# A change to a kernel

A Trainium2 kernel in raw Bass. Each change is traced through the code before it is run; then its result is given, and at the end why.

## The inputs

From the reference program:

~~~python
D_MODEL = 1024
BATCH = 1
SEQ = 256
DEPTH = 2
CHUNK = 64
Q_BLOCK = 128
ROPE_THETA = 10000.0
EPS = 1e-6
HG_HEADS = 4
HG_DIM = 128
HG_WIDTH = HG_HEADS * HG_DIM
AT_HEADS = 8
AT_KV_HEADS = 2
AT_DIM = 64
AT_WIDTH = AT_HEADS * AT_DIM
KV_WIDTH = AT_KV_HEADS * AT_DIM
IDX_HEADS = 4
IDX_DIM = 64
TOPK_MAX = 256
EVEN_IN = 4 * HG_WIDTH + AT_WIDTH + 2 * KV_WIDTH + IDX_HEADS * IDX_DIM + IDX_DIM + IDX_HEADS
MIX_WIDTH = HG_WIDTH + AT_WIDTH
SSM_INNER = 2 * D_MODEL
SSM_HEAD_DIM = 64
SSM_HEADS = SSM_INNER // SSM_HEAD_DIM
SSM_GROUPS = 4
SSM_STATE = 128
SSM_CONV = 4
SSM_CONV_CH = SSM_INNER + 2 * SSM_GROUPS * SSM_STATE
ODD_IN = SSM_INNER + SSM_CONV_CH + SSM_HEADS
MOE_GROUPS = 4
MOE_PER_GROUP = 8
MOE_EXPERTS = MOE_GROUPS * MOE_PER_GROUP
MOE_TOPK = 2
MOE_FF = 512
N_EVEN = (DEPTH + 1) // 2
N_ODD = DEPTH // 2
kernel_name = "hybrid_hgrn2_dsa_mamba2_hmoe"
~~~

The reference program's inputs, by name, type and shape:

~~~text
x: float32 [1, 256, 1024]
mix_norm: float32 [2, 1024]
ffn_norm: float32 [2, 1024]
ev_w_in: float32 [1, 1024, 3140]
hg_lb_logits: float32 [2, 512]
hg_out_norm: float32 [1, 512]
at_q_norm: float32 [1, 64]
at_k_norm: float32 [1, 64]
ev_w_out: float32 [1, 1024, 1024]
od_w_in: float32 [1, 1024, 5152]
od_conv_w: float32 [1, 4, 3072]
od_conv_b: float32 [1, 3072]
od_dt_bias: float32 [1, 32]
od_A_log: float32 [1, 32]
od_D: float32 [1, 32]
od_out_norm: float32 [1, 2048]
od_w_out: float32 [1, 2048, 1024]
moe_wg: float32 [2, 1024, 4]
moe_bg: float32 [2, 4]
moe_we: float32 [2, 1024, 32]
moe_be: float32 [2, 32]
moe_w1: float32 [2, 32, 1024, 512]
moe_w3: float32 [2, 32, 1024, 512]
moe_w2: float32 [2, 32, 512, 1024]
~~~

## The kernel

This version passes the check below. Parts that the changes do not touch are left out, as marked.

~~~python
import numpy as np
D, S, P = 1024, 256, 128
KT = D // P
NT = S // P
RING, EXTRA = 7, 5
SWDGE_BYTES = 512
UNIT = 4096
EPS = 1e-6
NEG = -1.0e30
GONE = -3.0e38
MARK = 3.0e38
HG = 4
TOPK = 64
EXPERTS, GROUP, CAP, FF = 32, 4, 32, 512
NGROUPS = EXPERTS // GROUP
ROUNDS = S // CAP
MIX_UNITS = (9, 15)
UPS, QUARTERS = 2 * GROUP, 4
# ... lines 19 to 25 stand in the diff
         [0, 1, 2, RING, RING + 1, RING + 2, 3, 4, RING + 4, 5, 6, RING + 3])
FIRST = [[PLACES[l].index(place) for place in FREED[l]] for l in range(2)]
C_ID, C_STRICT, C_IOTA, C_THR = 0, 128, 256, 512
C_KEEP = 520
C_ADM, C_CS, C_END = 520, 1032, 1160
V_MIX, V_FFN, V_HG, V_LB, V_OD, V_CB, V_CW = 0, 16, 32, 36, 44, 60, 84
S_VEC, S_FG, S_WR, S_BR, S_QK, S_DT, S_DSK, S_END = 0, 180, 196, 772, 844, 972, 980, 1012
E_Q, E_F, E_I, E_G, E_AQ, E_AK, E_AV, E_IQ, E_IK = 0, 512, 1024, 1536, 2048, 2560, 2688, 2816, 3072
BATCHES = [(0, list(range(8))), (1, [0, 1, 4, 5]), (1, [2, 3, 6, 7])]
PE_ORDER = [("half", (5, 0)), ("level", 0), ("half", (5, 1)), ("level", 1), ("turned", 0), ("level", 2), ("score", 0), ("half", (6, 0)),
            ("turn", 0), ("level", 3), ("value", 0), ("score", 1), ("half", (6, 1)), ("turn", 1), ("level", 4), ("value", 1), ("score", 2),
            ("level", 5), ("level", 6), ("turn", 2), ("level", 7), ("value", 2), ("level", 8)]
DVE_ORDER = [("keys", 0), ("keys", 1), ("norms", 0), ("query", 0), ("mix", 1), ("mix", 2), ("level", 0), ("rope", 0), ("rope", 1),
             ("level", 1), ("mix", 3), ("level", 2), ("mix", 4), ("score", 0), ("level", 3), ("mix", 5), ("value", 0), ("score", 1),
             ("level", 4), ("mix", 6), ("value", 1), ("score", 2), ("level", 5), ("mix", 7), ("level", 6), ("mix", 8), ("level", 7),
             ("value", 2), ("level", 8), ("sum", 0)]
ACT_ORDER = [("level", 1), ("level", 2), ("queries", 0), ("half", (5, 0)), ("level", 3), ("level", 4), ("half", (5, 1)), ("turned", 0),
             ("level", 5), ("score", 0), ("level", 6), ("half", (6, 0)), ("turn", 0), ("score", 1), ("level", 7), ("half", (6, 1)),
             ("turn", 1), ("score", 2), ("level", 8), ("turn", 2), ("gate", 0)]
LEVEL_BANK = (0, 0, 0, 0, 0, 0, 2, 0, 2)
OUT_BLOCKS = [[1, 0], [0, 1, 2, 3]]
EVEN = [(E_IQ, 324), (E_F, 512), (E_AK, 256), (E_AQ, 512), (E_Q, 512), (E_I, 512), (E_G, 512)]
ODD = [(4096, 512), (5120, 32), (4608, 512)] + [(2048 + 512 * u, 512) for u in range(4)] + \
      [(512 * u, 512) for u in range(4)]
INS = (len(EVEN), len(ODD))
WORDS = [[KT * n for _, n in cols] + [UNIT] * (MIX_UNITS[i] - len(cols)) for i, cols in enumerate((EVEN, ODD))]
PROJ = [0, 2] + [3 + g for g in range(4)] + [7 + g for g in range(4)]
PROJ_PAIRS = ((0, 1), (2, 3))
HT_BANK = (4, 4, 0)
HT_SQ = (0, 2, 9)
HT_NEW = (0, 0, 22)
SSD_AT = [(4, 1), (4, 3), (5, 1), (5, 3), (6, 0), (6, 2), (6, 3), (7, 0), (7, 2), (7, 3), (8, 0), (8, 2), (8, 3), (9, 0), (9, 2), (9, 3)]
def conv_col(c):
    return 16 + c if c < 8 else c - 8
def slot_of(layer, unit):
    return (unit + MIX_UNITS[0] * layer) % RING
def build(nc, A, out):
    import concourse.bass as bass
    from concourse import mybir
    from contextlib import ExitStack
    f32, i32 = mybir.dt.float32, mybir.dt.int32
    ALU, ACT, AX = mybir.AluOpType, mybir.ActivationFunctionType, mybir.AxisListType
    ctx = ExitStack()
    with ctx:
        def sb(name, shape, dt=f32, c=ctx):
            return c.enter_context(nc.sbuf_tensor(name, shape, dt))
        def sem(name):
            return ctx.enter_context(nc.semaphore(name))
        class Chain:
            def __init__(self, eng, s, base=0):
                self.eng, self.s, self.base, self.n = eng, s, base, 0
            def put(self, ins):
                self.n += 1
                ins.then_inc(self.s, 1)
            def wait(self):
                self.eng.wait_ge(self.s, self.base + self.n)
            def link(self, ins):
                self.put(ins)
                self.wait()
        ring = sb("ring", [P, RING, UNIT])
        con = sb("con", [P, C_KEEP])
        extra34 = sb("extra34", [P, 2 * UNIT])
        extra3, extra4 = extra34[:, 0:UNIT], extra34[:, UNIT:2 * UNIT]
# ... lines 89 to 93 left out
        hT = sb("hT", [P, KT, S])
        small = sb("small", [P, S_END])
# ... lines 96 to 103 left out
        vT = small[:, S_VEC:S_VEC + 180]
        fg = small[:, S_FG:S_FG + 16].rearrange("p (l k) -> p l k", l=2)
        wr = small[:, S_WR:S_WR + 576].rearrange("p (l k n) -> p l k n", l=2, k=KT)
        br = small[:, S_BR:S_BR + 72].rearrange("p (l n) -> p l n", l=2)
        qkn = small[:, S_QK:S_QK + 128].rearrange("p (a d) -> p a d", a=2)
        dts = small[:, S_DT:S_DT + 8]
        dsk = small[:, S_DSK:S_DSK + 32]
# ... lines 111 to 115 left out
        with ExitStack() as c:
# ... lines 117 to 119 left out
            tt_ = sb("tt_", [P, 8, S], c=c)
            av = sb("av", [P, NT, P], c=c)
            iw = sb("iw", [P, NT, 4], c=c)
            sc = sb("sc", [P, NT, S], c=c)
# ... lines 124 to 143 left out
        with ExitStack() as c:
            xsT = sb("xsT", [P, 16, S], c=c)
            xd0 = sb("xd0", [P, 2048], c=c)
            xd = (xd0, extra3[:, 2048:4096])
            zz = sb("zz", [P, 8, S], c=c)
# ... lines 149 to 151 left out
            h2 = sb("h2", [P, KT, S], c=c)
            every = (hT[:, 4:8, :], sb("every", [P, 4, S], c=c)[:, :, :])
            bs = sb("bs", [P, 2, S], c=c)
            cumT = sb("cumT", [P, S], c=c)
            dtT = sb("dtT", [P, S], c=c)
# ... lines 157 to 164 left out
        lw = xn[:, :, :].rearrange("p a d -> p (a d)")[:, 0:384 * NL].rearrange("p (n t) -> p n t", n=NL)
        def yT(g, k):
            return xd[k // 2][:, 512 * g + 256 * (k % 2):512 * g + 256 * (k % 2) + 256]
        with ExitStack() as c:
            extra1 = sb("extra1", [P, UNIT], c=c)
            xT = sb("xT", [P, KT, P], c=c)
            gates_ = sb("gates_", [P, 1024], c=c)
            extra20 = sb("extra20", [P, 2 * UNIT], c=c)
            rr = sb("rr", [P, 16], c=c)
        extra2, extra0 = extra20[:, 0:UNIT], extra20[:, UNIT:2 * UNIT]
        pgT = gates_[:, 0:256].rearrange("p (t n) -> p t n", t=NT)
        heT = gates_[:, 256:768].rearrange("p (e n) -> p e n", e=GROUP)
        ys = xT[:, :, :].rearrange("p k s -> p (k s)")
        rest = hT[:, 4:8, :].rearrange("p k s -> p (k s)")
        pg = rest[:, 0:256].rearrange("p (t e c) -> p t e c", t=NT, e=GROUP)
        sel = rest[:, 256:512].rearrange("p (e c) -> p e c", e=8)
        sg, he = rest[:, 512:640], rest[:, 640:768]
        kept = rest[:, 896:1024].rearrange("p (a t e) -> p a t e", a=2, t=NT)
        early = gates_[:, :]
        def place(c0, *shape):
            n = int(np.prod(shape))
            names = "abc"[0:len(shape)]
            spec = "p (" + " ".join(names) + ") -> p " + " ".join(names)
            return early[:, c0:c0 + n].rearrange(spec, **dict(zip(names, shape)))
        lg, gp, gr = place(0, NT, 36), place(72, NT, 16), place(104, NT, 16)
        ep, er = place(136, NT, 40), place(216, NT, 40)
        m8, arg, g4 = place(296, 4, NT, 8), place(360, NT, 36), place(432, NT, 4)
        chosen = place(440, 2, NT, 32)
        in_con = sem("in_con")
        cu_in = [sem(f"cu_in{b}") for b in range(2)]
        sums = nc.dram_tensor("sums", [8, 4 * S], f32).ap()
        in_first, in_second, in_unit, in_small, in_x, ones_ok = (sem(n) for n in ("in_first", "in_second", "in_unit", "in_small", "in_x", "ones_ok"))
        full = [[sem(f"full{l}_{s}") for s in range(RING + EXTRA)] for l in range(2)]
        mixed = [sem("mixed0")]
        used = [sem(f"used{l}") for l in range(2)]
        rw_ok, xn_ok, hT_ps, hT_v, hT_a = (sem(n) for n in ("rw_ok", "xn_ok", "hT_ps", "hT_v", "hT_a"))
        sq_ok, rms_ok = sem("sq_ok"), sem("rms_ok")
        x_new, wr_ok = sem("x_new"), sem("wr_ok")
        dch, ach = sem("dch"), sem("ach")
        e_out, e_dve, e_half, half_ps, sg_ok = sem("e_out"), sem("e_dve"), sem("e_half"), sem("half_ps"), sem("sg_ok")
        rs_ps = sem("rs_ps")
        rot_ok, rot_ps, rot_t = sem("rot_ok"), sem("rot_ps"), sem("rot_t")
        ix_ps, ix_rel, ix_ok, gate_in, gate_fn = sem("ix_ps"), sem("ix_rel"), sem("ix_ok"), sem("gate_in"), sem("gate_fn")
        ql_ps, at_max, at_exp, at_tps, at_t, pv_ps, at_o = (sem(n) for n in
            ("ql_ps", "at_max", "at_exp", "at_tps", "at_t", "pv_ps", "at_o"))
        kb_ok = sem("kb_ok")
        ex_in, ex_out, lv_x, lv_ps, lv_ok = sem("ex_in"), sem("ex_out"), sem("lv_x"), sem("lv_ps"), sem("lv_ok")
        ov_ok, ho_ps, gg_ok, on_ok = sem("ov_ok"), sem("ho_ps"), sem("gg_ok"), sem("on_ok")
        mo_ps, mo_acc, mo_t = [sem("mo_ps")], [sem("mo_acc")], [sem("mo_t")]
        dt_ps, dt_b, dt_fn, dt_ok, dn_ps, dn_ok = (sem(n) for n in ("dt_ps", "dt_b", "dt_fn", "dt_ok", "dn_ps", "dn_ok"))
        h2_ps, h2_raw, h2_ok, dg_ok, rb_ps, rb_ok = (sem(n) for n in ("h2_ps", "h2_raw", "h2_ok", "dg_ok", "rb_ps", "rb_ok"))
        pr_ps, tap_ok, bs_ok, cv_ok, act_ok, xs_ps, xs_ok, z_ok = (sem(n) for n in
            ("pr_ps", "tap_ok", "bs_ok", "cv_ok", "act_ok", "xs_ps", "xs_ok", "z_ok"))
        cb_ps, cb_ok, cu_out, lx_ok, le_ok, lm_ok, yy_ps, yy_ok = (sem(n) for n in
            ("cb_ps", "cb_ok", "cu_out", "lx_ok", "le_ok", "lm_ok", "yy_ps", "yy_ok"))
        gt_ok, sq_in, yt_ok, sa_ps, sa_ok, sb_ps, sb_ok, o_ps, al_ex = (sem(n) for n in
            ("gt_ok", "sq_in", "yt_ok", "sa_ps", "sa_ok", "sb_ps", "sb_ok", "o_ps", "al_ex"))
        rt_ps, rt_in, rt_ex, rt_sel, rk_ps, rt_ok, lg_ok, ga_ok, fold, acc = (sem(n) for n in
            ("rt_ps", "rt_in", "rt_ex", "rt_sel", "rk_ps", "rt_ok", "lg_ok", "ga_ok", "fold", "acc"))
# ... lines 224 to 230 stand in the diff
                return mixed[0], unit + 1
            if unit == 1:
                return dt_ps, 1
            if unit >= 11:
                return o_ps, 2 * (unit - 11) + 2
            return pr_ps, 4 * PROJ.index(unit) + 4
        def wslot(layer, unit, n):
            return ring[:, slot_of(layer, unit), 0:(UNIT // 512 if n <= 512 else 4) * n].rearrange("p (k n) -> p k n", n=n)
        def full_at(layer, unit):
            return 16 * (unit // RING + 1)
        def moe_slot(layer, u):
            place = PLACES[layer][u]
            return place if place >= RING else slot_of(layer, MIX_UNITS[layer] + place)
        def moe_memory(layer, u):
            slot = moe_slot(layer, u)
            return (extra0, extra1, extra2, extra3, extra4)[slot - RING][:, :] if slot >= RING else ring[:, slot, :]
        def pair_memory(layer, pair):
            slot = moe_slot(layer, 2 * pair)
            if slot >= RING:
                return (extra20 if slot == RING + 2 else extra34)[:, :]
            return ring[:, slot:slot + 2, :].rearrange("p s c -> p (s c)")
        def moe_full(layer, u):
            slot = moe_slot(layer, u)
            return 16 * (sum(slot_of(layer, v) == slot for v in range(MIX_UNITS[layer])) + 1)
        block = ctx.enter_context(nc.Block())
        @block.sync
        def _(sp):
            def mix_unit(layer, unit):
                src = (evin, odin)[layer][unit] if unit < INS[layer] else (evout, odout)[layer][unit - INS[layer]]
# ... lines 260 to 272 stand in the diff
            sp.dma_start(hT[:, 0:4, :], A["x_cols"][:, 0:4, :]).then_inc(in_first, 16)
            sp.dma_start(ring[:, slot_of(0, 0), 0:cut], evin[0][:, 0:cut]).then_inc(in_unit, 16)
            sp.dma_start(hT[:, 4:8, :], A["x_cols"][:, 4:8, :]).then_inc(in_second, 16)
            sp.dma_start(ring[:, slot_of(0, 0), cut:2 * cut], evin[0][:, cut:2 * cut]).then_inc(full[0][slot_of(0, 0)], 16)
            mix_unit(0, 1)
            for t in range(NT):
                sp.dma_start(x[:, t, :], A["x"][0, P * t:P * t + P, :]).then_inc(in_x, 16)
            sp.dma_start(con[:, :], A["con"][:, 0:C_KEEP]).then_inc(in_con, 16)
            sp.dma_start(extra4[:, 3072:3072 + C_END - C_KEEP], A["con"][:, C_KEEP:C_END]).then_inc(in_con, 16)
            sp.dma_start(lvl[:, :, :], A["lvl"]).then_inc(in_con, 16)
            sp.dma_start(small[:, S_FG:S_END], A["small"][:, S_FG:S_END]).then_inc(in_small, 16)
            for layer in range(2):
                for v in range(2 - 2 * layer, MIX_UNITS[layer]):
                    if v >= RING:
                        sp.wait_ge(*emptied(layer, v - RING))
                    elif layer == 1:
                        sp.wait_ge(used[0], last_step * STEP_UNITS + PLACES[0].index(v) + 1)
                    mix_unit(layer, v)
                for u in FIRST[layer]:
                    place = PLACES[layer][u]
                    if place < RING - 1:
                        sp.wait_ge(*emptied(layer, MIX_UNITS[layer] - RING + place))
                    elif place == RING - 1:
                        sp.wait_ge(*((mo_acc[0], NT), (o_ps, 8))[layer])
                    elif place == RING + 3:
                        sp.wait_ge(xn_ok, 2 * layer + 2)
                        sp.wait_ge(fold, layer + 1)
                    else:
                        if layer == 0:
                            sp.wait_ge(mo_t[0], 2)
                        if layer == 1 and place == RING:
                            sp.wait_ge(pr_ps, 40)
                        sp.wait_ge(*(((on_ok, 1),) * EXTRA, ((lm_ok, SSM_H), (sq_in, 16), (sa_ps, SSM_G), None, (lm_ok, SSM_H)))[layer][place - RING])
                    moe_unit(layer, u, 0)
                for u in range(STEP_UNITS):
                    sp.wait_ge(used[layer], u + 1)
                    moe_unit(layer, u, 1)
# ... lines 310 to 316 stand in the diff
                        sp.wait_ge(used[layer], i * STEP_UNITS + u + 1)
                        moe_unit(layer, u, (i + 1) % NGROUPS)
            for c0, c1, q in ((0, 512, 1), (512, 768, 2), (768, 1024, 3)):
                for t in range(NT):
                    sp.wait_ge(x_new, 26 + 2 * (q - 1) + t + 1)
                    sp.dma_start(out[0, P * t:P * t + P, c0:c1], x[:, t, c0:c1]).then_inc(stored, 16)
            sp.wait_ge(stored, 16 * 3 * NT)
        @block.tensor
        def _(pe):
            mm, tr = nc.tensor.matmul, nc.tensor.transpose
            def turnover(b, n):
                for _ in range(n):
                    mm(bank[b][:, :], warm[:, 0:P], warm, start=True, stop=True)
            def loaded(layer, unit):
                pe.wait_ge(full[layer][slot_of(layer, unit)], full_at(layer, unit))
            def raw_rows(n, t, h):
                pe.wait_ge(x_new, HT_NEW[n] + 2 * t + h + 1)
                for k in range(4 * h, 4 * h + 4):
                    last = tr(bank[HT_BANK[n] + 2 * t + h][:, P * (k % 4):P * (k % 4) + P], x[:, t, P * k:P * k + P], ident)
                last.then_inc(hT_ps, 1)
            def rows_half(unit, t, b):
                n = EVEN[unit][1]
                w = wslot(0, unit, n)
                for k in range(KT):
                    last = mm(bank[b][:, 0:n], hT[:, k, P * t:P * t + P], w[:, k, :], start=(k == 0), stop=(k == KT - 1))
                return last
            def cols_half(unit, c2, b):
                w = wslot(0, unit, 512)
                for c in (2 * c2, 2 * c2 + 1):
                    for k in range(KT):
                        last = mm(bank[b][:, 256 * (c % 2):256 * (c % 2) + 256], w[:, k, P * c:P * c + P],
                                  hT[:, k, :], start=(k == 0), stop=(k == KT - 1))
                return last
            def head_transposes(pairs):
                for s_ in pairs:
                    for t in range(NT):
                        last = tr(bank[4 + s_ // 2][:, 256 * (s_ % 2) + P * t:256 * (s_ % 2) + P * t + P],
                                  rb[:, t, 2 * s_:2 * s_ + 2, :].rearrange("p h d -> p (h d)"), ident)
                    if s_ % 2 or s_ == 4:
                        last.then_inc(rot_ps, 1)
            pe.wait_ge(ones_ok, 1)
            turnover(7, 13)
            n0 = EVEN[0][1]
            for half_ in range(2):
                if half_:
                    loaded(0, 0)
                else:
                    pe.wait_ge(in_unit, 16)
                for t in range(NT):
                    for k in range(4 * half_, 4 * half_ + 4):
                        if t == 0:
                            pe.wait_ge((hT_v, hT_a)[half_], k % 4 + 1)
                        last = mm(bank[t][:, 0:n0], hT[:, k, P * t:P * t + P], wslot(0, 0, n0)[:, k, :], start=(k == 0), stop=(k == KT - 1))
            last.then_inc(mixed[0], 1)
            loaded(0, 1)
            cols_half(1, 0, 2)
            pe.wait_ge(rw_ok, 3)
            for t in range(NT):
                last = mm(bank[5][:, P * t:P * t + P], ones[:, 0:P], dg0[:, t, :], start=True, stop=True)
# ... lines 376 to 473 left out
            def out_transposes(u, src):
                for b in (2 * u, 2 * u + 1):
                    for i in range(2):
                        for t in range(NT):
                            k = 2 * (b % 2) + i
                            last = tr(bank[4 + b][:, 256 * i + P * t:256 * i + P * t + P], src[:, t, P * k:P * k + P], ident)
# ... lines 480 to 493 left out
                        last.then_inc(mo_acc[0], 1)
                if not u and 1 in rows and 3 in ks:
                    last.then_inc(mixed[0], 1)
            pe.wait_ge(at_o, 3)
            out_transposes(0, ao)
            hgrn_sum(0)
            pe.wait_ge(ov_ok, 1)
            out_product(0, (0,))
            pe.wait_ge(ov_ok, 2)
            out_product(0, (1,), (0, 1))
            pe.wait_ge(on_ok, 1)
            out_transposes(1, xn)
            out_product(0, (1,), (2, 3))
            out_product(1)
            def next_rows(q):
                for t in range(NT):
                    pe.wait_ge(x_new, 4 + 2 * max(q - 1, 0) + t + 1)
                    for k in (2 * q, 2 * q + 1):
                        last = tr(bank[4 + q][:, 256 * (k % 2) + P * t:256 * (k % 2) + P * t + P], x[:, t, P * k:P * k + P], ident)
                last.then_inc(h2_ps, 1)
            def moe(layer, n):
                m = M[layer]
                def router(t, h):
                    pe.wait_ge((hT_v, hT_a)[h], 2 + 2 * n + t + 1)
                    for k in range(4 * h, 4 * h + 4):
                        last = mm(bank[4][:, 36 * t:36 * t + 36], hT[:, k, P * t:P * t + P], wr[:, layer, k, :], start=(k == 0), stop=(k == KT - 1))
                    if t and h:
                        last.then_inc(rt_ps, 1)
                pe.wait_ge(wr_ok, 1)
                router(0, 0)
                raw_rows(n, 1, 0)
                router(0, 1)
                raw_rows(n, 1, 1)
                router(1, 0)
                router(1, 1)
                def keep_x(a):
                    return mm(bank[a][:, :], ident, x[:, a // 2, 512 * (a % 2):512 * (a % 2) + 512], start=True, stop=False)
                for a in range(4):
                    last = keep_x(a)
                last.then_inc(fold, 1)
                pe.wait_ge(rt_sel, layer + 1)
                for t in range(NT):
                    for s_ in range(t + 1):
                        last = mm(bank[5][:, 32 * t:32 * t + 32], strict if s_ == t else ones[:, 0:P], chosen[:, 0, s_, :], start=(s_ == 0), stop=(s_ == t))
                last.then_inc(rk_ps, 1)
                for s_ in range(NT):
                    last = mm(bank[4][:, 64:96], ones[:, 0:P], chosen[:, 0, s_, :], start=(s_ == 0), stop=(s_ == NT - 1))
                last.then_inc(rk_ps, 1)
                pe.wait_ge(xn_ok, 2 * n)
                def step(i, end, begin=False):
                    def gather(b, k0, n):
                        for k in range(k0, k0 + n):
                            for t in range(NT):
                                last = mm(bank[b][:, P * (k - k0):P * (k - k0) + P], xn[:, t, P * k:P * k + P],
                                          sel[:, 4 * t:4 * t + 4, :].rearrange("p e c -> p (e c)"), start=(t == 0), stop=(t == NT - 1))
                        last.then_inc(m["ga_ps"], 1)
                    def gates():
                        pe.wait_ge(m["pg_ok"], i + 1)
                        for t in range(NT):
# ... lines 553 to 559 stand in the diff
                    def rows_ready(part):
                        pe.wait_ge(m["xt_ok"], part + 1 if begin else i * 2 + 3 + part)
                    def up(e, part, ks=range(4)):
                        u = 2 * e + part
                        landed(u)
                        w = moe_memory(layer, u).rearrange("p (w k f) -> p k w f", k=4, w=2)
                        for k in ks:
                            for j in range(4):
                                last = mm(bank[4 + e % 2][32 * j:32 * j + 32, 0:256], xT[:, 4 * part + k, CAP * e:CAP * e + CAP],
                                          w[:, k, :, 256 * (j // 2) + j % 2:256 * (j // 2) + 256:2], start=(part == 0 and k == 0), stop=(part == 1 and k == 3))
                        if 3 in ks:
                            last.then_inc(used[layer], 1)
                    def turn(e):
                        pe.wait_ge(m["he_ok"], i * 4 + e + 1)
                        tr(bank[7][:, 0:P], he, ident).then_inc(m["ht_ps"], 1)
                    def down(q):
                        u = UPS + q
                        landed(u)
                        if q == 0:
                            pe.wait_ge(m["pt_ok"], i + 1)
                            pe.wait_ge(m["ht_ok"], i * 4 + 4)
                        w = moe_memory(layer, u).rearrange("p (e j n) -> p e j n", e=GROUP, j=4)
                        for j in range(4):
                            for e in range(GROUP):
                                last = mm(bank[6 + q % 2][32 * e:32 * e + 32, 256 * (q // 2):256 * (q // 2) + 256], heT[:, e, CAP * j:CAP * j + CAP],
                                          w[:, e, j, :], start=(j == 0), stop=(j == 3))
                        last.then_inc(used[layer], 1)
                    def scatter(q):
                        last_quarter = end and q == 3
                        if last_quarter:
                            pe.wait_ge(x_new, (6, 28)[layer])
                        pe.wait_ge(m[("yv_ok", "ya_ok")[q % 2]], i * 2 + q // 2 + 1)
                        for t in range(NT):
                            o = bank[2 * t][:, 0:256] if last_quarter else bank[2 * t + q // 2][:, 256 * (q % 2):256 * (q % 2) + 256]
                            last = mm(o, pgT[:, t, :], ys[:, 256 * q:256 * q + 256], start=last_quarter, stop=end and q > 0)
                            if end and q:
                                last.then_inc(acc, 1)
                    pe.wait_ge(m["s_ok"], i + 1)
                    if begin:
                        gather(6, 0, 2)
                        gather(7, 2, 2)
                        rows_ready(0)
                        up(0, 0, (0, 1))
                        rows_ready(1)
                        up(0, 0, (2, 3))
                        gather(6, 4, 2)
                        gather(7, 6, 2)
                        rows_ready(2)
                        up(0, 1, (0, 1))
                        rows_ready(3)
                        up(0, 1, (2, 3))
                        gates()
                    else:
                        gather(6, 0, 4)
                        gather(7, 4, 4)
                        rows_ready(0)
                        gates()
                        up(0, 0)
                        rows_ready(1)
# ... lines 619 to 646 left out
                last_step = pe.value_load(rounds[0:1, 2 + layer:3 + layer], min_val=NGROUPS - 1, max_val=ROUNDS * NGROUPS - 1)
# ... lines 648 to 651 left out
            def proj_tile(u, q):
                w = wslot(1, PROJ[u], 512)
                if q == 0:
                    loaded(1, PROJ[u])
                    if u == 1:
                        pe.wait_ge(h2_ok, KT)
# ... lines 658 to 663 left out
                for k in range(KT):
                    if u == 0 and q == 0:
                        pe.wait_ge(h2_raw, k + 1)
                    last = mm(o, w[:, k, P * q:P * q + P], (h2 if u else hT)[:, k, :], start=(k == 0), stop=(k == KT - 1))
# ... lines 668 to 673 left out
            def dt_product():
                loaded(1, 1)
                w = wslot(1, 1, 32)
                for k in range(KT):
                    for q in range(4):
                        last = mm(bank[6][32 * q:32 * q + 32, 0:S], w[:, k, :], hT[:, k, :], start=(k == 0), stop=(k == KT - 1))
# ... lines 680 to 686 left out
            def cb_product(g):
# ... lines 688 to 690 left out
                elif g:
# ... lines 692 to 694 left out
                mm(bank[7][:, 0:S], bT[:, g, 0:P], cT[:, g, :], start=True, stop=True)
                mm(bank[7][:, S:S + P], bT[:, g, P:S], cT[:, g, P:S], start=True, stop=True).then_inc(cb_ps, 1)
# ... lines 697 to 705 left out
            def y_pair(p):
# ... lines 707 to 710 left out
                for s_ in range(NT):
                    for w in range(2):
                        h, l_ = 2 * p + w, lw[:, (2 * p + w) % NL, :]
                        last = mm(bank[6][64 * w:64 * w + 64, P * s_:S], xd[s_][:, 64 * h:64 * h + 64],
                                  l_[:, S * s_:S + P * s_], start=(s_ == 0), stop=(s_ == 1))
                last.then_inc(yy_ps, 1)
            def square_rows(g):
# ... lines 718 to 720 left out
                elif g:
# ... lines 722 to 724 left out
                for q in range(4):
                    last = mm(bank[7][32 * q:32 * q + 32, 0:S], ones[:, 0:32], zz[:, 4 * (g % 2) + q, :], start=True, stop=True)
                last.then_inc(sa_ps, 1)
            def square_sums(groups):
                pe.wait_ge(sa_ok, groups[-1] + 1)
                for g in groups:
                    for t in range(NT):
                        last = mm(bank[7][:, S + 2 * g + t:S + 2 * g + t + 1], sq_row[:, g % 3, P * t:P * t + P], part32[:, :], start=True, stop=True)
                last.then_inc(sb_ps, 1)
            def out_tile(g, t, ks):
                w = wslot(1, 11 + g, 1024)
                if ks[0] == 0:
# ... lines 737 to 741 left out
                    elif g == 1 and t == 0:
                        pe.wait_ge(lx_ok, SSM_H)
                    elif g == 1:
# ... lines 745 to 791 left out
        def _(act):
# ... lines 793 to 796 left out
            for k in range(4, KT):
# ... lines 798 to 875 left out
            def moe(layer, n):
# ... lines 877 to 893 left out
                def step(i):
                    act.wait_ge(m["pt_ps"], i + 1)
                    fn(pgT[:, :, :], bank[6][:, 0:S].rearrange("p (t n) -> p t n", t=NT), ACT.Copy).then_inc(m["pt_ok"], 1)
                    for e in range(GROUP):
                        act.wait_ge(used[layer], i * STEP_UNITS + 2 * e + 2)
                        fn(sg, bank[4 + e % 2][:, 0:P], ACT.Silu).then_inc(m["si_ok"], 1)
                    for q in (1, 3):
                        act.wait_ge(used[layer], i * STEP_UNITS + UPS + q + 1)
# ... lines 902 to 905 left out
                with act.Fori(1, nr * NGROUPS) as i:
                    step(i)
            moe(0, 1)
            for k in range(KT):
# ... lines 910 to 918 left out
            def tap(c):
                if c < 4:
                    act.wait_ge(bs_ok, c + 1)
                    src = bs[:, c % 2, :]
                else:
                    act.wait_ge(pr_ps, 2 * (c // 2) + 2)
                    src = proj_bank(c // 4, c % 4)
                j = V_CW + 24 * 3 + conv_col(c)
                fn(conv_dst(c), src, ACT.Identity, scale=vT[:, j:j + 1], bias=vT[:, V_CB + conv_col(c):V_CB + conv_col(c) + 1]).then_inc(tap_ok, 1)
# ... lines 928 to 946 left out
            def square_take(g):
# ... lines 948 to 950 left out
                fn(sq_row[:, g % 3, :], bank[7][:, 0:S], ACT.Copy).then_inc(sa_ok, 1)
# ... lines 952 to 962 left out
            def sums_in(b):
                if b >= 2:
                    act.wait_ge(lx_ok, 4 * b - 4)
                act.dma_start(every[b % 2].rearrange("p h t -> p (h t)"), sums[b:b + 1, :].to_broadcast([P, 4 * S])).then_inc(cu_in[b % 2], 16)
# ... lines 967 to 1032 left out
        def _(dve):
# ... lines 1034 to 1119 left out
            for l in range(2):
                for k in range(KT):
# ... lines 1122 to 1124 left out
            ch.link(v_.tensor_copy(rsb0, bank[5][:, 0:S]))
            dve.wait_ge(mixed[0], 2)
            for c in range(2):
                last = tt(lb_[:, 2 * c:2 * c + 2, :], bank[2 + c][:, :].rearrange("p (h t) -> p h t", h=2),
                          bc(rsb0.unsqueeze(1), [P, 2, S]), ALU.mult)
# ... lines 1130 to 1171 left out
            def query(_):
                dve.wait_ge(mixed[0], 5)
                for c in range(2):
                    last = tt(qT[:, 2 * c:2 * c + 2, :], bank[c][:, :].rearrange("p (h t) -> p h t", h=2),
                              bc(rsb0.unsqueeze(1), [P, 2, S]), ALU.mult)
# ... lines 1177 to 1251 left out
            def moe(layer, n):
# ... lines 1253 to 1332 left out
                ch.link(ts(rr[:, 2:3], rr[:, 1:2], float(NGROUPS), -1.0, ALU.mult, ALU.add))
# ... lines 1334 to 1337 left out
                def step(i):
# ... lines 1339 to 1343 left out
                    for q in (0, 2):
                        dve.wait_ge(used[layer], i * STEP_UNITS + UPS + q + 1)
# ... lines 1346 to 1348 left out
                with dve.Fori(1, nr * NGROUPS) as i:
                    tt(sel4, bc(rk[:, :, bass.ds((i % NGROUPS) * GROUP, GROUP)].unsqueeze(3), [P, NT, GROUP, CAP]),
                       bc(ranks[:, bass.ds((i // NGROUPS) * CAP, CAP)].unsqueeze(1).unsqueeze(2), [P, NT, GROUP, CAP]), ALU.is_equal).then_inc(m["s_ok"], 1)
                    dve.wait_ge(m["s_ok"], i + 1)
                    for t in range(NT):
                        gt = kept[:, 0, t, bass.ds((i % NGROUPS) * GROUP, GROUP)].unsqueeze(2)
# ... lines 1355 to 1385 left out
            v_.tensor_copy(rsb[:, :], bank[7][:, 0:S]).then_inc(rb_ok, 1)
            dve.wait_ge(rb_ok, 1)
            dve.wait_ge(h2_raw, KT)
            for k in range(KT):
# ... lines 1390 to 1392 left out
            def conv(c):
# ... lines 1394 to 1399 left out
                src = bs[:, c % 2, :] if c < 4 else proj_bank(c // 4, c % 4)
# ... lines 1401 to 1403 left out
                ch.link(stt(dst[:, 1:S], src[:, 0:S - 1], w(2), dst[:, 1:S], ALU.mult, ALU.add))
                ch.link(stt(dst[:, 2:S], src[:, 0:S - 2], w(1), dst[:, 2:S], ALU.mult, ALU.add))
                stt(dst[:, 3:S], src[:, 0:S - 3], w(0), dst[:, 3:S], ALU.mult, ALU.add).then_inc(cv_ok, 1)
            def step_sizes():
                dve.wait_ge(dt_ps, 1)
                ch.link(tt(dtmp[:, 7, :], bank[6][:, 0:S], rsb[:, :], ALU.mult))
# ... lines 1410 to 1442 left out
            def spread(p):
# ... lines 1444 to 1446 left out
                for w in range(2):
                    h = 2 * p + w
                    l_, b = lw[:, h % NL, :], every[p // 2 % 2][:, h % 4, :]
                    ts(l_[:, 0:S], b, dnat[:, 0, 1, h:h + 1], 0.0, ALU.add, ALU.min)
                    ts(l_[:, S:S + P], b[:, P:S], dnat[:, 1, 1, h:h + 1], 0.0, ALU.add, ALU.min).then_inc(lx_ok, 1)
# ... lines 1452 to 1456 left out
            def y_add(p):
# ... lines 1458 to 1460 left out
                stt(y, y, dch_[:, p:p + 1], bank[6][:, 0:S], ALU.mult, ALU.add).then_inc(yy_ok, 1)
# ... lines 1462 to 1467 left out
            def y_scale(part):
                a, n = ((0, 6), (6, 2))[part]
                dve.wait_ge(sb_ps, part + 1)
                ts(st[:, 16 + a:16 + a + n], bank[7][:, S + a:S + a + n], 1.0 / 512, EPS, ALU.mult, ALU.add).then_inc(sb_ok, 1)
# ... lines 1472 to 1554 left out
            weigh(13)
            spread(14)
            gate(2)
            weigh(14)
            y_add(13)
            spread(15)
            weigh(15)
            y_add(14)
            y_add(15)
            gate(3)
            y_scale(0)
            out_add(0, 0)
            out_add(0, 1)
            y_scale(1)
            for g, t in ((1, 0), (1, 1), (2, 0), (2, 1), (3, 0)):
                out_add(g, t)
            first_rows(2)
            out_add(3, 1)
            moe(1, 2)
_INPUTS = ["x", "mix_norm", "ffn_norm", "ev_w_in", "hg_lb_logits", "hg_out_norm", "at_q_norm", "at_k_norm", "ev_w_out", "od_w_in",
           "od_conv_w", "od_conv_b", "od_dt_bias", "od_A_log", "od_D", "od_out_norm", "od_w_out", "moe_wg", "moe_bg", "moe_we",
           "moe_be", "moe_w1", "moe_w3", "moe_w2"]
PACKED = ("mix_norm", "ffn_norm", "hg_out_norm", "hg_lb_logits", "od_out_norm", "od_conv_b", "od_conv_w", "moe_wg", "moe_we",
          "moe_bg", "moe_be", "at_q_norm", "at_k_norm", "od_dt_bias", "od_A_log", "od_D", "ev_w_in", "ev_w_out", "od_w_in", "od_w_out", "moe_w1", "moe_w3", "moe_w2")
def constants():
    p = np.arange(P)
    con = np.zeros((P, C_END), np.float32)
    con[:, C_ID:C_ID + P] = np.eye(P)
    con[:, C_STRICT:C_STRICT + P] = p[:, None] < p[None, :]
    for t in range(NT):
        q_chunk, k_chunk = (P * t + p) // 64, np.arange(S) // 64
        con[:, C_ADM + S * t:C_ADM + S * (t + 1)] = np.where(k_chunk[None, :] <= q_chunk[:, None], 0.0, NEG)
        inv = np.exp(np.float32(-np.log(10000.0)) * np.arange(32, dtype=np.float32) / np.float32(32)).astype(np.float32)
        ang = (P * t + p).astype(np.float32)[:, None] * inv[None, :]
        con[:, C_CS + 64 * t:C_CS + 64 * t + 32] = np.cos(ang)
        con[:, C_CS + 64 * t + 32:C_CS + 64 * t + 64] = np.sin(ang)
    con[:, C_IOTA:C_IOTA + CAP * ROUNDS] = np.arange(1, CAP * ROUNDS + 1)
    con[:, C_THR:C_THR + 8] = CAP * np.arange(8)
    lvl = np.zeros((P, 8, P), np.int32)
    lvl[:, 0, :] = np.eye(P)
    for v in range(1, 8):
        half = 64 >> (v - 1)
        s_, t_ = p[:, None], p[None, :]
        lvl[:, v, :] = (s_ // (2 * half) == t_ // (2 * half)) & (s_ // half % 2 == 0) & (t_ // half % 2 == 1)
    return con, lvl
def in_units(w, cols):
    units = np.zeros((len(cols), P, UNIT), np.float32)
    for u, (c0, n) in enumerate(cols):
        units[u, :, 0:KT * n] = w[:, c0:c0 + n].reshape(KT, P, n).transpose(1, 0, 2).reshape(P, KT * n)
    return units
def out_units(w, blocks):
    tiles = w.reshape(-1, 4, P, D)[blocks]
    return tiles.transpose(0, 2, 1, 3).reshape(len(blocks), P, UNIT)
def expert_units(w1, w3, w2):
    layers = w1.shape[0]
    units = np.empty((layers, NGROUPS, STEP_UNITS, P, UNIT), np.float32)
    ups = units[:, :, 0:UPS].reshape(layers, NGROUPS, GROUP, 2, P, 2, 2048)
    for i, w in enumerate((w1, w3)):
        ups[:, :, :, :, :, i] = w.reshape(layers, NGROUPS, GROUP, P, 2, 2048).transpose(0, 1, 2, 4, 3, 5)
# ... lines 1614 to 1621 stand in the diff
    small = np.zeros((P, S_END), np.float32)
    small[:, S_VEC:S_FG] = np.concatenate([cols(w[n]) for n in ("mix_norm", "ffn_norm", "hg_out_norm", "hg_lb_logits", "od_out_norm",
                                                                "od_conv_b", "od_conv_w")], 1)
    small[:, S_FG:S_WR] = w["ffn_norm"].reshape(2, P, KT).transpose(1, 0, 2).reshape(P, 16)
    router = np.concatenate([w["moe_wg"], w["moe_we"]], 2).reshape(2, KT, P, 36)
    small[:, S_WR:S_BR] = router.transpose(2, 0, 1, 3).reshape(P, 576)
    small[:, S_BR:S_QK] = every(np.concatenate([w["moe_bg"], w["moe_be"]], 1))
    small[:, S_QK:S_DT] = every(np.concatenate([w["at_q_norm"], w["at_k_norm"]], 1))
    small[:, S_DT] = np.tile(w["od_dt_bias"][0], 4)
    small[:, S_DT + 1] = np.tile(w["od_A_log"][0], 4)
    small[:, S_DSK:S_END] = every(w["od_D"])
    return small
def kernel(**inputs):
    import concourse.bacc as bacc
    from concourse import mybir
    from concourse.bass_utils import run_bass_kernel_spmd
    nc = bacc.Bacc("TRN2", target_bir_lowering=False, num_devices=1, dynamic_dma_scratch_size=SWDGE_BYTES)
# ... lines 1639 to 1648 stand in the diff
        A[name] = nc.dram_tensor("in_" + name, a.shape, mybir.dt.from_np(a.dtype), kind="ExternalInput").ap()
    out = nc.dram_tensor("out", (1, S, D), mybir.dt.float32, kind="ExternalOutput").ap()
    build(nc, A, out)
    r = run_bass_kernel_spmd(nc, [arrays], core_ids=[0])
    return r.results[0]["out"]
~~~

## The check

Each version is built for the chip and then run in the instruction-level simulator with its race detector on. The run must end, and the outputs must be finite and agree with the reference within bounds. A version can fail by a data race, a semaphore race, a deadlock, NaN or inf, wrong values, a read of memory that it has not written, or a refusal by the build. The simulator fills memory that was never written with NaN and refuses most reads of bytes that still belong to an earlier tile.

## Change 1, to the kernel above

~~~diff
--- before.py
+++ after.py
@@ -19,7 +19,7 @@
 STEP_UNITS = UPS + QUARTERS
 SSM_H, SSM_G = 32, 4
 PAIRS, NL = 16, 4
-PAIRS_UP = 4
+QUAD, PAIRS_UP = 4, 4
 PLACES = ([0, 1, 2, 3, RING + 2, RING, 5, 6, RING + 3, RING + 4, 4, RING + 1],
           [0, 1, 2, 3, RING + 2, RING, 4, 5, RING + 3, RING + 4, RING + 1, 6])
 FREED = ([0, 1, 2, 3, 4, RING, RING + 1, RING + 2, RING + 4, 5, 6, RING + 3],
@@ -224,7 +224,7 @@
         names = ("s_ok", "pg_ok", "ga_ps", "xt_ok", "pt_ps", "pt_ok", "si_ok", "he_ok", "ht_ps", "ht_ok", "yv_ok", "ya_ok")
         M = [{n: sem(f"{n}{l}") for n in names} for l in range(2)]
         stored = sem("stored")
-        evin, odin, pairw, lonew = A["ev_in_units"], A["od_in_units"], A["moe_pairs"], A["moe_lone"]
+        evin, odin, quadw, pairw, lonew = A["ev_in_units"], A["od_in_units"], A["moe_quads"], A["moe_pairs"], A["moe_lone"]
         evout, odout = A["ev_out_units"], A["od_out_units"]
         def emptied(layer, unit):
             if layer == 0:
@@ -260,13 +260,15 @@
                 words = WORDS[layer][unit]
                 sp.dma_start(ring[:, slot_of(layer, unit), 0:words], src[:, 0:words]).then_inc(full[layer][slot_of(layer, unit)], 16)
             def moe_unit(layer, u, group):
-                if u < 2 * PAIRS_UP:
-                    src = pairw[layer, bass.ds(group, 1), u // 2, :, u % 2, :]
+                if u < QUAD:
+                    src = quadw[layer, bass.ds(group, 1), :, u, :]
+                elif u < 2 * PAIRS_UP:
+                    src = pairw[layer, bass.ds(group, 1), (u - QUAD) // 2, :, u % 2, :]
                 else:
                     src = lonew[layer, bass.ds(group, 1), u - 2 * PAIRS_UP, :, :]
                 sp.dma_start(moe_memory(layer, u), src.rearrange("g p c -> (g p) c")).then_inc(full[layer][moe_slot(layer, u)], 16)
             def moe_pair(layer, pair, group):
-                sp.dma_start(pair_memory(layer, pair), pairw[layer, bass.ds(group, 1), pair, :, :, :].rearrange("g p w c -> (g p) (w c)")) \
+                sp.dma_start(pair_memory(layer, pair), pairw[layer, bass.ds(group, 1), pair - QUAD // 2, :, :, :].rearrange("g p w c -> (g p) (w c)")) \
                     .then_inc(full[layer][moe_slot(layer, 2 * pair)], 16)
             cut = WORDS[0][0] // 2
             sp.dma_start(small[:, 0:S_FG], A["small"][:, 0:S_FG]).then_inc(in_first, 16)
@@ -310,7 +312,11 @@
                 sp.wait_ge(rt_ok, layer + 1)
                 last_step = sp.value_load(rounds[0:1, 2 + layer:3 + layer], min_val=NGROUPS - 1, max_val=ROUNDS * NGROUPS - 1)
                 with sp.Fori(1, last_step) as i:
-                    for pair in range(PAIRS_UP):
+                    sp.wait_ge(used[layer], i * STEP_UNITS + QUAD)
+                    sp.dma_start(ring[:, 0:QUAD, :].rearrange("p s c -> p (s c)"),
+                                 quadw[layer, bass.ds((i + 1) % NGROUPS, 1), :, :, :].rearrange("g p w c -> (g p) (w c)")) \
+                        .then_inc(full[layer][moe_slot(layer, 0)], 16)
+                    for pair in range(QUAD // 2, PAIRS_UP):
                         sp.wait_ge(used[layer], i * STEP_UNITS + 2 * pair + 2)
                         moe_pair(layer, pair, (i + 1) % NGROUPS)
                     for u in range(2 * PAIRS_UP, STEP_UNITS):
@@ -553,7 +559,7 @@
                             last = tr(bank[6][:, P * t:P * t + P], pg[:, t, :, :].rearrange("p e c -> p (e c)"), ident)
                         last.then_inc(m["pt_ps"], 1)
                     def landed(u):
-                        if u < 2 * PAIRS_UP and u % 2:
+                        if 0 < u < QUAD or u < 2 * PAIRS_UP and u % 2:
                             pe.wait_ge(full[layer][moe_slot(layer, u)], moe_full(layer, u) + (0 if begin else 16))
                         else:
                             pe.wait_ge(full[layer][moe_slot(layer, u)], i * 16 + moe_full(layer, u))
@@ -1614,8 +1620,9 @@
     units[:, :, 0:UPS] = ups.reshape(layers, NGROUPS, UPS, P, UNIT)
     downs = w2.reshape(layers, NGROUPS, GROUP, 2, P, 2, QUARTERS, 256).transpose(0, 1, 6, 4, 2, 3, 5, 7)
     units[:, :, UPS:] = downs.reshape(layers, NGROUPS, QUARTERS, P, UNIT)
-    pairs = units[:, :, 0:2 * PAIRS_UP].reshape(layers, NGROUPS, PAIRS_UP, 2, P, UNIT).transpose(0, 1, 2, 4, 3, 5)
-    return pairs, units[:, :, 2 * PAIRS_UP:]
+    quads = units[:, :, 0:QUAD].transpose(0, 1, 3, 2, 4)
+    pairs = units[:, :, QUAD:2 * PAIRS_UP].reshape(layers, NGROUPS, PAIRS_UP - QUAD // 2, 2, P, UNIT).transpose(0, 1, 2, 4, 3, 5)
+    return quads, pairs, units[:, :, 2 * PAIRS_UP:]
 def small_rows(w):
     cols = lambda a: a.reshape(-1, P).T
     every = lambda a: np.broadcast_to(a.reshape(1, -1), (P, a.size))
@@ -1639,10 +1646,10 @@
     con, lvl = constants()
     arrays, A = {}, {}
     whole = {n: np.asarray(inputs[n]) for n in _INPUTS}
-    moe_pairs, moe_lone = expert_units(whole["moe_w1"], whole["moe_w3"], whole["moe_w2"])
+    moe_quads, moe_pairs, moe_lone = expert_units(whole["moe_w1"], whole["moe_w3"], whole["moe_w2"])
     packed = [("ev_in_units", in_units(whole["ev_w_in"][0], EVEN)), ("ev_out_units", out_units(whole["ev_w_out"][0], OUT_BLOCKS[0])),
               ("od_in_units", in_units(whole["od_w_in"][0], ODD)), ("od_out_units", out_units(whole["od_w_out"][0], OUT_BLOCKS[1])),
-              ("small", small_rows(whole)), ("x_cols", whole["x"][0].reshape(S, KT, P).transpose(2, 1, 0)), ("moe_pairs", moe_pairs), ("moe_lone", moe_lone)]
+              ("small", small_rows(whole)), ("x_cols", whole["x"][0].reshape(S, KT, P).transpose(2, 1, 0)), ("moe_quads", moe_quads), ("moe_pairs", moe_pairs), ("moe_lone", moe_lone)]
     for name, a in [(n, whole[n]) for n in _INPUTS if n not in PACKED] + packed + [("con", con), ("lvl", lvl)]:
         a = np.ascontiguousarray(a)
         arrays["in_" + name] = a
~~~

### Trace

1. The diff, hunk by hunk.
- Constants: `QUAD, PAIRS_UP = 4, 4`, so units 0..3 form a quad.
- DRAM names: `quadw` joins `pairw` and `lonew`.
- `moe_unit`: units 0..3 read `quadw[..., :, u, :]`. Units 4..7 read `pairw` at index `(u - QUAD) // 2`. `moe_pair` uses index `pair - QUAD // 2`.
- SP loop: one DMA into `ring[:, 0:QUAD, :]`, after `used[layer]` reaches `i * STEP_UNITS + QUAD`, incrementing `full[layer][moe_slot(layer, 0)]`. The pair loop now runs over pairs 2 and 3.
- `landed`: units 1, 2 and 3 get the fixed wait that odd units had.
- `expert_units` and `kernel`: three arrays are returned and packed, adding `moe_quads`.

2. Host shapes. `units[:, :, 0:QUAD]` is (2, 8, 4, 128, 4096). `transpose(0, 1, 3, 2, 4)` gives (2, 8, 128, 4, 4096). The pairs slice 4:8 reshapes to (2, 8, 2, 2, 128, 4096) and becomes (2, 8, 2, 128, 2, 4096). Lone units 8..11 are unchanged. `packed` carries `moe_quads`, and the loop `A[name] = nc.dram_tensor("in_" + name, ...)` declares it as it does `moe_pairs`, so `A["moe_quads"]` exists. This closes.

3. Single loads. `quadw[layer, ds(group, 1), :, u, :]` is (1, 128, 4096), and "g p c -> (g p) c" gives [128, 4096], matching `moe_memory`. For u = 4 the pair index is 0 and w is 0; for u = 7 they are 1 and 1. `moe_pair` sends pair 2 to index 0 and pair 3 to index 1. Sources agree with the host layout.

4. Shape of the quad DMA. The destination `ring[:, 0:4, :]` is [128, 16384], which is 65,536 contiguous bytes per partition. The source "g p w c -> (g p) (w c)" is [128, 16384], and its w and c are contiguous. The partition is dim 0 on the SBUF side. The Trainium skill (DMA: Bandwidth & Descriptors) warns of 65,535 descriptors per engine. Eight partitions per engine with long runs stay far below that. The operand closes as legal.

5. Which slots hold units 0..3? `slot_of(layer, unit)` is `(unit + 9 * layer) % 7`, and `moe_slot` calls it with `MIX_UNITS[layer] + place`.
- Layer 0: place p goes to (9 + p) % 7, so places 0..6 are slots 2, 3, 4, 5, 6, 0, 1.
- Layer 1: place p goes to (24 + p) % 7, so places 0..6 are slots 3, 4, 5, 6, 0, 1, 2.

With `PLACES[0] = [0, 1, 2, 3, RING + 2, RING, 5, 6, ...]`, layer 0 has units 0..3 in slots 2, 3, 4, 5, units 6 and 7 in slots 0 and 1, and unit 10 (place 4) in slot 6. With `PLACES[1]`, units 0..3 are in slots 3..6, units 6 and 7 in slots 0 and 1, and unit 11 in slot 2.

The new DMA does not use these slots: it names `ring[:, 0:QUAD, :]`, slots 0..3. In contrast `pair_memory` uses `ring[:, slot:slot + 2, :]` with `slot = moe_slot(layer, 2 * pair)`. In layer 0 the quad DMA therefore covers units 6, 7, 0 and 1, and misses slots 4 and 5.

6. Does any wait order the quad write against PE's reads of slots 0 and 1? Take layer 0, first trip, i = 1. SP waits `used[0] >= 1 * 12 + 4 = 16`. PE increments `used` once per unit, in `up(e, part)` when `3 in ks` and in `down(q)`. Step 0 contributes 12, so 16 means units 0..3 of step 1 were consumed. Units 6 and 7 of step 1 are `up(3, 0)` and `up(3, 1)`, which bring `used` to 19 and 20. They read `moe_memory(0, 6) = ring[:, 0, :]` and `moe_memory(0, 7) = ring[:, 1, :]`.

PE waits only in `landed(6)` on `full[0][0]` and `landed(7)` on `full[0][1]`. The quad DMA increments `full[0][2]`, because `moe_slot(0, 0)` is 2. Hence nothing places its write of slots 0 and 1 before or after those matmul reads. SP proceeds at 16 and the reads come at 19 and 20.

7. Is another write to the same bytes also unordered? Before the loop, `moe_unit(0, 6, 1)` and `moe_unit(0, 7, 1)` are issued after `used` reaches 7 and 8, writing slots 0 and 1. SP does not wait for `full`, and PE having consumed units 0..3 of step 1 says nothing about `full[0][0]` or `full[0][1]`. Later in the same trip, pair 3 writes `ring[:, 0:2, :]` after `used >= 20`, with no wait on the quad DMA's completion. All come from SP, but the Trainium skill (DMA: Bandwidth & Descriptors) states that DMAs through the same engine or queue are not ordered, and only the completion semaphore orders them. So write against write is unordered as well.

8. Does the loop run at all? `last_step` has `min_val=NGROUPS - 1`, which is 7. `sp.Fori(1, last_step)` is entered at i = 1 and its last trip is `last_step - 1`, so at least trips 1..6 occur when the value is 7. The fault is met on trip 1 in layer 0, whatever the routing.

9. Middle trip, i = 3, for the data. The wait is 40, the source group is 4. Slot 2, where PE reads unit 0, receives unit 2; slot 3, read as unit 1, receives unit 3; slots 4 and 5 keep group 1's units 2 and 3. So the values would be wrong too, after the race. On the last trip the same misplacement recurs. In layer 1, slots 0..2 hold units 6, 7 and 11, still to be read when `used` is `12 * i + 4`.

10. Semaphore counts. `full[0][2]` gets 16 from each initial or step 1 load and 16 per trip from the quad DMA, and `landed(0)` waits `i * 16 + moe_full(0, 0)`. Trip 1 loads step 2, so the counts match. `landed(1..3)` waits for the step 1 increment only, and PE passes unit 0 first in each step (`up(0, 0)`). The waits are reachable, so no deadlock comes from them. The quad's own increments on one semaphore are separated by the `used` waits that need the earlier landing.

11. Forecast. The host packing, the source indices and the semaphore counts hold. The destination is wrong: slots 0..3 instead of 2..5 or 3..6. The first consequence is an unordered DMA write of slots 0 and 1 against PE reads of units 6 and 7, and against other DMA writes there, on the first loop trip of layer 0. Wrong expert weights rank second, since the race detector meets the overlapping accesses during the run, before the outputs are compared. A data race is expected.

Verdict before the run: it fails with a data race (chance of passing: 2 in 100).

### Result

The version failed with a data race.

~~~text
RaceCondition: Single-core race (core 0)
WRITE(ring) without proper synchronization with prior op WRITE(ring) that updates full0_1 to 64, but this WRITE only waited on full0_1 >= 48. Both are SDMA packets (numbered per (queue, engine) ring, over the whole run, in the order their producers registered them): prior is packets on HWDGE queue of SP (qSPDynamicHW) engines 0,1,2,3,4,5,6,7,8,9,10,11,12,13,14,15 (#38 on engine 0); current is packets on HWDGE queue of SP (qSPDynamicHW) engines 0,1,2,3,4,5,6,7,8,9,10,11,12,13,14,15 (#43 on engine 0): same ring (engine 0), but no packet from #38 up to (not including) #43 carries DMB or WB, and a [cut]
Prior Instruction I-117 :  SP DMACopy wait:S[used0]>=8 out=[dt.float32@ring_set+4096:[[28672, 128], [1, 4096]]] in=[dt.float32@in_moe_pairs_set+3149824:[[8192, 128], [1, 4096]]] queue=qSPDynamicHW mode=Copy oob_is_err=True cce_op=AluOpType.bypass single_packet=False ant_dge_precooked=True  update:S[full0_1]+=16
Current Instruction I-154 :  SP DMACopy out=[dt.float32@ring_set:[[28672, 128], [1, 16384]], R64[SP_bcreg0_lo:SP_bcreg0_hi]] in=[dt.float32@in_moe_quads_set:R[SP_tmp_152][[16384, 128], [1, 16384]], R64[SP_bcreg0_lo:SP_bcreg0_hi]] queue=qSPDynamicHW mode=Copy oob_is_err=True cce_op=AluOpType.bypass single_packet=False ant_dge_precooked=True  update:S[full0_2]+=16
~~~

## Trying a fix

Steps 5 and 7 found it: I-154 starts at slot 0 and overwrites I-117's unit 7 load (`ring_set+4096`, `full0_1` to 64, waited only to 48). The destination must start at `moe_slot(layer, 0)`, whose four slots the `used` wait frees.

~~~diff
--- before.py
+++ after.py
@@ -314,5 +314,5 @@
                 with sp.Fori(1, last_step) as i:
                     sp.wait_ge(used[layer], i * STEP_UNITS + QUAD)
-                    sp.dma_start(ring[:, 0:QUAD, :].rearrange("p s c -> p (s c)"),
+                    sp.dma_start(ring[:, moe_slot(layer, 0):moe_slot(layer, 0) + QUAD, :].rearrange("p s c -> p (s c)"),
                                  quadw[layer, bass.ds((i + 1) % NGROUPS, 1), :, :, :].rearrange("g p w c -> (g p) (w c)")) \
                         .then_inc(full[layer][moe_slot(layer, 0)], 16)
~~~

The quad now fills slots 2..5 in layer 0 and 3..6 in layer 1, exactly units 0..3. PE passes `landed` for all four before `used` reaches `i * STEP_UNITS + QUAD`, so earlier writes and reads are ordered. From step 2 on, units 1..3 rest on unit 0's wait, which PE takes first. The remaining risk is a second fault past the old stopping point, such as the 65,536-byte rows; it appears small. Chance of passing: 93 in 100.

The patched version passed the check.

The run confirms that the build accepts the quad DMA with its 65,536-byte rows and that both layers end free of races with values within bounds; the patched version was not run on a chip. The patch cures the fault: it moves the destination onto units 0..3 and adds no wait. It gives up nothing of the change, and the printed code shows no other place to mend.

## Why change 1 failed

The rule, from the Trainium skill's DMA page, is that one queue does not order a later DMA's write after an earlier DMA's write; a wait for the earlier DMA's full completion count does. Before the change `pair_memory` took its slot from `moe_slot`, so each write fell on the units that the `used` wait before it covered. A chip would be harmed even with lucky timing: in layer 0, units 2 and 3 would land in the slots read as units 0 and 1.

The trace in hindsight. The forecast of a data race was right. Steps 5 and 7 decided it: step 5 by setting the constant slots against those of `moe_slot`, step 7 by finding that the quad write has no order after the earlier load into slot 1.

Step 6's race with PE's reads and step 9's wrong weights are sound by the code, but the run stopped before showing either. The patched version has neither, since its quad write stays on units 0..3.

In step 6 the order of the later `up` calls rests partly on left-out lines; the printed `used` waits in the activation `step` support it.

To carry over. When several loads into a rotating ring are merged into one DMA, compute the destination slots for each layer from the slot function, and check that the waits before the DMA cover both the landing of the last write and the last read of every slot it touches.
